# A change to a kernel

A Trainium2 kernel in raw Bass for eight cores. Each change is traced through the code before it is run; then its result is given, and at the end why.

## The inputs

From the reference program:

~~~python
D_MODEL = 1024
BATCH = 8
SEQ = 4096
DEPTH = 1
HEAD_DIM = 64
GRID_W = 64
NA_HEADS = 8
NA_WIN_ROWS = 8
NA_WIN_COLS = 16
NA_QBLOCK_COLS = 16
NA_KBLOCK_COLS = 32
DIL_GROUPS = ((128, 1), (512, 4), (2048, 16))
DIL_HEADS_PER_GROUP = 4
DIL_HEADS = DIL_HEADS_PER_GROUP * len(DIL_GROUPS)
NA_WIDTH = NA_HEADS * HEAD_DIM
DIL_WIDTH = DIL_HEADS * HEAD_DIM
DIL_OUT_WIDTH = DIL_HEADS_PER_GROUP * HEAD_DIM
IN_WIDTHS = (NA_WIDTH, NA_WIDTH, NA_WIDTH, DIL_WIDTH, DIL_WIDTH, DIL_WIDTH, D_MODEL, D_MODEL)
IN_WIDTH = sum(IN_WIDTHS)
D_FF = 4 * D_MODEL
PLE_DIM = 256
ROPE_THETA = 10000.0
RMS_EPS = 1e-6
NEG_INF = -1e30
def setup_inputs(seed: int = 0) -> dict:
    key = jax.random.key(seed)
    ks = jax.random.split(key, 20)
    f32 = jnp.float32
    def nrm(k, shape, fan_in):
        return jax.random.normal(k, shape, f32) * (fan_in ** -0.5)
    def gain(k, shape):
        return 1.0 + 0.01 * jax.random.normal(k, shape, f32)
    return {
        "x": jax.random.normal(ks[0], (BATCH, SEQ, D_MODEL), f32),
        "p": jax.random.normal(ks[1], (DEPTH, BATCH, SEQ, PLE_DIM), f32),
        "positions": (jnp.arange(SEQ, dtype=jnp.int32)[None, :]
                      + jax.random.randint(ks[2], (BATCH, 1), 0, 1024, dtype=jnp.int32)),
        "g_mix": gain(ks[3], (DEPTH, D_MODEL)),
        "w_in": nrm(ks[4], (DEPTH, D_MODEL, IN_WIDTH), D_MODEL),
        "rpb": 0.02 * jax.random.normal(ks[5], (DEPTH, NA_HEADS, 2 * NA_WIN_ROWS - 1, 2 * NA_WIN_COLS - 1), f32),
        "w_branch_na": nrm(ks[6], (DEPTH, NA_WIDTH, D_MODEL), NA_WIDTH),
        "w_branch_dil": nrm(ks[7], (DEPTH, DIL_OUT_WIDTH, D_MODEL), DIL_OUT_WIDTH),
        "w_out": nrm(ks[8], (DEPTH, D_MODEL, D_MODEL), D_MODEL),
        "g_mlp": gain(ks[9], (DEPTH, D_MODEL)),
        "w_up": nrm(ks[10], (DEPTH, D_MODEL, D_FF), D_MODEL),
        "w_down": nrm(ks[11], (DEPTH, D_FF, D_MODEL), D_FF),
        "g_ple": gain(ks[12], (DEPTH, D_MODEL)),
        "w_ple_gate": nrm(ks[13], (DEPTH, D_MODEL, D_MODEL), D_MODEL),
        "w_ple_proj": nrm(ks[14], (DEPTH, PLE_DIM, D_MODEL), PLE_DIM),
        "g_final": gain(ks[15], (D_MODEL,)),
    }
~~~

## The kernel

This version passes the check below. Parts that the changes do not touch are left out, as marked.

~~~python
import numpy as np
import ml_dtypes
from contextlib import ExitStack
import concourse.bass as bass
import concourse.mybir as mybir
from concourse.bass_utils import run_bass_kernel_spmd
F32 = mybir.dt.float32
BF16 = mybir.dt.bfloat16
I32 = mybir.dt.int32
ALU = mybir.AluOpType
AF = mybir.ActivationFunctionType
SEQ = 4096
# ... lines 13 to 15 left out
PI_SAFE = 3.1415925
TWO_PI = 6.283185307179586
CW1 = 6.28125
CW2 = TWO_PI - CW1
DILS = (1, 4, 16)
DIL_ORDER = (2, 1, 0)
NA_TAB = 736
N_NA = 32
# ... lines 24 to 30 stand in the diff
ENGINES = ("pe", "act", "dve", "pool", "sp")
class Sem:
    def __init__(self, handle, at):
        self.handle, self.n, self.at = handle, 0, at
    def up(self, *keys, by=1):
        self.n += by
        for k in keys:
            self.at[k] = (self.handle, self.n)
        return self.handle
class Waiter:
    def __init__(self, e, at):
        self.e, self.at, self.seen = e, at, {}
    def wait_ge(self, *key):
        if key not in self.at:
            return
        sem, n = self.at[key]
        if self.seen.get(sem.num, 0) < n:
            self.e.wait_ge(sem, n)
            self.seen[sem.num] = n
class Ring:
    def __init__(self, name, count, at):
        self.name, self.count, self.at, self.n, self.last = name, count, at, 0, {}
    def take(self, w, *value):
        i = self.n % self.count
        self.n += 1
        if i in self.last:
            w.wait_ge("free", self.name, *self.last[i])
        self.last[i] = value
        self.at["held", self.name, value] = i
        return i
    def held(self, *value):
        return self.at.get(("held", self.name, value), 0)
def _blk(w):
    K, N = w.shape
    return np.ascontiguousarray(w.reshape(K // 128, 128, N // 128, 128).transpose(2, 1, 0, 3))
def _prep_shared(inp):
# ... lines 67 to 81 stand in the diff
        wN[pi] = w_in[:, cols].reshape(8, 128, 256).transpose(1, 0, 2)
    sh["wN"] = wN.reshape(4, 128, 8 * 256)
    sh["wNV"] = np.ascontiguousarray(w_in[:, 1024:1536].reshape(8, 128, 512).transpose(1, 0, 2).reshape(128, 4096))
# ... lines 85 to 89 left out
    def rows(w, s, hf):
# ... lines 91 to 108 left out
    tab = np.empty((8, 128, 4, NA_TAB), f32)
    for i in range(4):
        kc = (8 + 16 * i + np.arange(16)) % 64 if i < 3 else np.concatenate([np.arange(8), np.arange(56, 64)])
        qc = 16 * i + np.arange(32) if i < 3 else np.concatenate([np.arange(16), np.arange(48, 64)])
        cs = np.clip(qc - 8, 0, 48)[None, :]
# ... lines 114 to 127 left out
    half = 32
    invf = (f32(10000.0) ** (-(np.arange(half, dtype=f32)) / f32(half))).astype(f32)
    cst = np.zeros((128, 4), f32)
# ... lines 131 to 173 left out
def unit(dc):
    u = dc // 8
    return u, u // 3, DIL_ORDER[u % 3], dc % 8
def spread(ap, d, n):
    if d == 1:
        return ap[:, 512 * n:512 * n + 512]
    if d == 4:
        return ap.rearrange("p (j r) -> p r j", r=4)[:, n // 2, 512 * (n % 2):512 * (n % 2) + 512]
    return ap.rearrange("p (j r) -> p r j", r=16)[:, 2 * n:2 * n + 2, :]
def build_program(at):
    nc = bass.Bass("TRN2", target_bir_lowering=False)
    def din(name, shape, dt):
        return nc.dram_tensor(name, list(shape), dt, kind="ExternalInput").ap()
    x_d = din("x", [SEQ, D], F32)
    p_d = din("p", [SEQ, 256], F32)
    pos_d = din("pos", [1, SEQ], I32)
# ... lines 190 to 196 stand in the diff
    wA_d = din("wA", [128, 4096], F32)
    wB_d = din("wB", [128, 2048], F32)
    wPP_d = din("wPP", [128, 2048], F32)
    grows_d = din("grows", [4, D], F32)
    rpbx_d = din("rpbx", [8, 128, 4 * NA_TAB], F32)
    out_d = nc.dram_tensor("out", [SEQ, D], F32, kind="ExternalOutput").ap()
    wSb_d = nc.dram_tensor("wSb", [N_LOADS, 128, 4096], BF16).ap()
# ... lines 204 to 210 stand in the diff
        def sb(stack, name, shape, dt):
            return stack.enter_context(nc.sbuf_tensor("s_" + name, list(shape), dt))
        def sem(name):
            return Sem(es.enter_context(nc.semaphore(name)), at)
        banks = [es.enter_context(nc.psum_tensor(f"bank{i}", [128, 512], F32)) for i in range(8)]
        ptr_b = banks[7][:, :].bitcast(BF16)
        identb = sb(es, "identb", [128, 128], BF16)
        cst = sb(es, "cst", [128, 4], F32)
        dmask = sb(es, "dmask", [128, 1024], BF16)
        mhalf = sb(es, "mhalf", [128, 1], F32)
        with ExitStack() as mix:
            aT = sb(mix, "aT", [128, 8, SEQ], BF16)
# ... lines 223 to 225 left out
            with ExitStack() as phn:
                bias0 = sb(phn, "bias0", [128, 2, 4, NA_TAB], F32)
                wv = sb(phn, "wv", [128, 8, 512], BF16)
                vst = [sb(phn, f"vst{i}", [128, 4, 4, 192], BF16) for i in range(2)]
# ... lines 230 to 238 left out
                pad = sb(phn, "bias_pad", [128, 2 * 4 * NA_TAB], F32)
                wqk = [sb(phn, f"wqk{i}", [128, 8, 256], BF16) for i in range(2)]
# ... lines 241 to 263 stand in the diff
        wA = sb(es, "wA", [128, 4, 1024], BF16)
        wB = sb(es, "wB", [128, 2, 1024], BF16)
# ... lines 266 to 281 left out
        const_in = sem("const_in")
        pos_in = sem("pos_in")
        x_in = [sem(f"x_in{i}") for i in range(3)]
        wqk_in = [sem(f"wqk_in{i}") for i in range(2)]
        wv_in = sem("wv_in")
        bias_in = [sem(f"bias_in{i}") for i in range(2)]
# ... lines 288 to 297 stand in the diff
        aT_out = sem("aT_out")
        aTg_in = sem("aTg_in")
        yg_in = sem("yg_in")
        pb_in = sem("pb_in")
        h_in = [sem(f"h_in{i}") for i in range(2)]
        grow_in = sem("grow_in")
        out_done = sem("out_done")
        pe_done = sem("pe_done")
        act_done = sem("act_done")
        dve_done = sem("dve_done")
        pool_done = sem("pool_done")
# ... lines 309 to 317 left out
        ptr = Ring("PT", 4, at)
        osr = [Ring(f"os{i}", 2, at) for i in range(2)]
        rcr = Ring("recip", 2, at)
# ... lines 321 to 328 stand in the diff
        ps = Ring("ps", 7, at)
        psT = Ring("psT", 1, at)
        cnr = Ring("cn", 2, at)
# ... lines 332 to 335 left out
        def sp_program():
# ... lines 337 to 341 left out
            e.dma_start(out=dmask[:], in_=dmask_d[:, :]).then_inc(const_in.up(("const",), by=16), 16)
            def load_norm_x(t):
                if t < NT:
                    i = xr.take(w, t)
                    e.dma_start(out=xb[i][:], in_=x_d[t * 128:(t + 1) * 128, :]).then_inc(x_in[i].up(("x", t), by=16), 16)
            def keep_aT(f):
                for j in range(4):
                    w.wait_ge("aT", 4 * f + j)
# ... lines 350 to 368 stand in the diff
                        w.wait_ge("biased", 32 * (p - 2) + 31, hi)
                if p == 1:
                    for j in range(2):
                        w.wait_ge("an", NT - 1 - j)
                        w.wait_ge("square", NT - 1 - j)
                        w.wait_ge("free", "an", NT - 1 - j)
                for hi in range(2):
                    e.dma_start(out=bias[p % 2][:, hi], in_=rpbx_d[2 * p + hi].rearrange("p (i c) -> p i c", i=4)).then_inc(
                        bias_in[p % 2].up(("bias", p), by=16), 16)
# ... lines 378 to 387 left out
            def keep_y(*value):
                if value[0] == "na":
                    ft, n = divmod(value[1], 8)
                else:
                    _, P, _, n = unit(value[1])
# ... lines 393 to 396 left out
                e.dma_start(out=y_d[n][:, ft, :], in_=yst[i][:]).then_inc(yst_out[i].up(("free", "yst") + value, by=16), 16)
            def load_cs(dc):
                if dc < N_DIL:
# ... lines 400 to 460 stand in the diff
                w.wait_ge("end", 3, en)
            w.wait_ge("aT_kept", NG - 1)
# ... lines 463 to 465 left out
            e.dma_start(out=grow[:], in_=grows_d[1:4, :].partition_broadcast(128)).then_inc(grow_in.up(("grow",), by=16), 16)
# ... lines 467 to 505 left out
        def pool_program():
            e = nc.gpsimd
            w = Waiter(e, at)
            e.memset(mhalf[:], -0.5).then_inc(pool_done.up(("mhalf",)), 1)
# ... lines 510 to 517 stand in the diff
                if t < NT:
                    w.wait_ge("square", t)
                    e.tensor_scalar(out=ss[:, t:t + 1], in0=ss[:, t:t + 1], scalar1=1e-6, scalar2=None, op0=ALU.add).then_inc(
# ... lines 521 to 525 left out
            def scale_y(value, src):
# ... lines 527 to 529 left out
                for hi in range(2):
                    rows = slice(64 * hi, 64 * hi + 64)
                    keys = [("y", *value, hi), ("free", f"os{hi}", *value)]
# ... lines 533 to 536 left out
                    e.tensor_tensor(out=yst[i][rows, :], in0=src[hi][rows, :], in1=recip[j][rows, :], op=ALU.mult).then_inc(
                        pool_done.up(*keys), 1)
                settle()
            def convert(l):
                e.dma_start(out=wSb_d[l], in_=wS_d[l]).then_inc(conv_in.up(("conv", l), by=16), 16)
            def load_wdl(u):
                if u < 6:
# ... lines 544 to 562 stand in the diff
                    for j in range(4):
                        w.wait_ge("aT", 4 * n + j)
                src = aT[:, :, n * 512:(n + 1) * 512].rearrange("p k (r c) -> p k r c", r=8)
                dst = aTb[abk.held(n)][:, :, i, :].rearrange("p k (r c) -> p k r c", r=8)
                if i < 3:
                    e.tensor_copy(out=dst, in_=src[:, :, :, 8 + 16 * i:24 + 16 * i]).then_inc(pool_done.up(("aTb", n, i)), 1)
                else:
                    e.tensor_copy(out=dst[:, :, :, 0:8], in_=src[:, :, :, 0:8]).then_inc(pool_done.up(), 1)
# ... lines 571 to 576 stand in the diff
                        norm_rstd(4 * (m + 1) + i + 2)
# ... lines 578 to 582 left out
                if m in (8, 16):
                    w.wait_ge("proj_end", m // 8 - 1)
                    e.dma_start(out=wqk[(m // 8 + 1) % 2][:], in_=wN_d[m // 8 + 1].rearrange("p (k n) -> p k n", k=8)).then_inc(
                        wqk_in[(m // 8 + 1) % 2].up(("wqk", m // 8 + 1), by=16), 16)
                if 8 <= m < 32 and m % 2 == 1:
                    convert((m - 9) // 2)
# ... lines 589 to 607 stand in the diff
                    convert(23)
                if dc >= DLAG + 2 and unit(dc - DLAG - 2)[2] == 0:
                    _, _, _, n = unit(dc - DLAG - 2)
# ... lines 611 to 614 left out
            e.dma_start(out=wA[:], in_=wA_d.rearrange("p (k n) -> p k n", k=4)).then_inc(wpost_in[0].up(("wA",), by=16), 16)
# ... lines 616 to 633 left out
                    e.tensor_tensor(out=mxT[:, c, :], in0=mm_[mmr.held("na", g, c)][:], in1=mm_[mmr.held("dl", g, c)][:], op=ALU.add).then_inc(
                        pool_done.up(("mxT", g, c), ("free", "mm", "na", g, c), ("free", "mm", "dl", g, c)), 1)
# ... lines 636 to 659 left out
        def pe_program():
# ... lines 661 to 717 left out
            def na_pv(s_):
# ... lines 719 to 728 left out
                for hi in range(2):
# ... lines 730 to 745 left out
                    if keys:
                        m.then_inc(pe_done.up(*keys), 1)
            def dproj(half, dc):
                u, P, g, n = unit(dc)
# ... lines 750 to 756 stand in the diff
                u, P, g, n = unit(dc)
# ... lines 758 to 791 stand in the diff
                u, P, g, n = unit(dc)
                first, width, pieces = dil_pieces(g, n, hs)
# ... lines 794 to 800 left out
                for hi in range(2):
                    bk = banks[OB + ob.held("dil", dc, hi)]
# ... lines 803 to 819 left out
            for m in range(N_NA + NLAG + 1):
                for i in range(4):
# ... lines 822 to 831 left out
                    if m < 7:
# ... lines 833 to 851 stand in the diff
            for en in ("act", "dve", "pool"):
# ... lines 853 to 857 left out
            def transposes(key, kind, g, tt):
                psT.take(w, key, g, tt)
                w.wait_ge("cn", kind, g, tt)
                src = cn[cnr.held(kind, g, tt)]
# ... lines 862 to 900 left out
            def up(g):
                for fc in range(32):
                    wu, l = slot("U", g, fc // 4, "p (o k j) -> p o k j", o=4, k=8)
                    bk = banks[ps.take(w, "up", g, fc)]
                    for tt in range(4):
                        w.wait_ge("cT", "c", g, tt)
                    for kc in range(8):
                        m = e.matmul(bk[:, :], lhsT=wu[:, fc % 4, kc, :], rhs=cT[:, kc, :], start=(kc == 0), stop=(kc == 7))
                    m.then_inc(pe_done.up(("up", g, fc), ("slot_read", l), ("up_end", g)), 1)
# ... lines 910 to 968 left out
        def act_program():
# ... lines 970 to 993 left out
            def na_exp(s_):
                c, i = divmod(s_, 4)
                first, width, pieces = na_pieces(c % 8)
                j = ptr.take(w, "na", s_)
                w.wait_ge("biased", s_, 0)
                w.wait_ge("biased", s_, 1)
                e.activation(out=PT[j][:, :, 0:width], in_=bz[bzr.held(s_)][:, :, 0:width], func=AF.Exp).then_inc(
# ... lines 1001 to 1008 stand in the diff
            def reciprocal(value, src, ready):
                i = rcr.take(w, *value)
                for hi in (1, 0):
                    w.wait_ge(*ready, hi)
                    e.activation(out=recip[i][64 * hi:64 * hi + 64, :], in_=src[hi][64 - 64 * hi:128 - 64 * hi, :], func=AF.Ln).then_inc(
# ... lines 1014 to 1031 stand in the diff
                if dc < 6:
                    w.wait_ge("vd_ones", dc)
                e.copy(out=vd[i][:, :, :].rearrange("p b (g j) -> p b g j", g=3)[:, :, 0:3:2, :],
                       in_=banks[PJ + pj.held("dV", dc)][:, :].rearrange("p (b h j) -> p b h j", b=4, h=2)).then_inc(
                    act_done.up(("vd", dc), ("free", "pj", "dV", dc)), 1)
            def dil_exp(x):
                dc, hs = divmod(x, 2)
                u, P, g, n = unit(dc)
                first, width, pieces = dil_pieces(g, n, hs)
# ... lines 1041 to 1061 left out
            for m in range(N_NA + NLAG + 1):
                for i in range(4):
# ... lines 1064 to 1072 left out
                    if m < 7:
                        if i % 2:
                            norm_out(4 * (m + 1) + i)
# ... lines 1076 to 1094 stand in the diff
                    if hs == 0 and 0 <= a - 1 < N_DIL and unit(a - 1)[2] == 0:
                        n = unit(a - 1)[3]
# ... lines 1097 to 1171 left out
        def dve_program():
# ... lines 1173 to 1195 left out
            def v_out_(n, i):
                w.wait_ge("projV", n, i)
                w.wait_ge("vst_ones", n % 2)
                w.wait_ge("V_kept", n - 2)
# ... lines 1200 to 1202 left out
            def na_bias(s_):
                c, i = divmod(s_, 4)
                p, n = divmod(c, 8)
# ... lines 1206 to 1213 stand in the diff
                                           in1=bias[p % 2][:, hi, i, first:first + width], op0=ALU.mult, op1=ALU.add).then_inc(
                        dve_done.up(("biased", s_, hi), ("free", "sc", "na", s_, hi)), 1)
            def na_out(c):
                i = osr[0].take(w, "na", c)
# ... lines 1218 to 1246 stand in the diff
                src = banks[PJ + pj.held("AB", dc, half)]
                w.wait_ge("dproj", dc, half)
                w.wait_ge("cs", dc)
                e.tensor_tensor(out=tt_[i][:, 0, :], in0=src[:, :], in1=cs[j][:, 0, :], op=ALU.mult).then_inc(dve_done.up(), 1)
                keys = [("t", dc, half), ("free", "pj", "AB", dc, half)]
# ... lines 1252 to 1254 left out
            def dil_mask(x):
                dc, hs = divmod(x, 2)
                u, P, g, n = unit(dc)
                first, width, pieces = dil_pieces(g, n, hs)
# ... lines 1259 to 1263 left out
            def add_acc(dc):
                u, P, g, n = unit(dc)
                for hi in range(2):
# ... lines 1267 to 1269 left out
                    e.tensor_tensor(out=a, in0=banks[OB + ob.held("dil", dc, hi)][:, :], in1=a, op=ALU.add).then_inc(
# ... lines 1271 to 1274 left out
                if t in (1, 3):
                    norm_out(t - 1)
# ... lines 1277 to 1286 stand in the diff
                        v_out_(m - 1, i)
                    if m < 7:
                        norm(4 * (m + 1) + i + 1)
                        if i % 2 == 0:
# ... lines 1291 to 1302 stand in the diff
                    a = dc - DLAG - 1
                    if hs == 1 and 0 <= a < N_DIL and unit(a)[2] != 2:
# ... lines 1305 to 1403 left out
    sh = _prep_shared(inputs)
    x = np.asarray(inputs["x"], np.float32)
    p = np.asarray(inputs["p"], np.float32)[0]
    pos = np.asarray(inputs["positions"], np.int32)
    if "nc" not in _CACHE:
        at = {}
# ... lines 1410 to 1421 left out
~~~

## The check

Each version is built for the chip and then run in the instruction-level simulator with its race detector on. The run must end, and the outputs must be finite and agree with the reference within bounds. A version can fail by a data race, a semaphore race, a deadlock, NaN or inf, wrong values, a read of memory that it has not written, or a refusal by the build. The simulator fills memory that was never written with NaN and refuses most reads of bytes that still belong to an earlier tile.

## Change 1, to the kernel above

~~~diff
--- before.py
+++ after.py
@@ -24,7 +24,8 @@
 N_DIL = 48
 LAG = 3
 NLAG = 3
-DLAG = 4
+DLAG = 10
+VLAG = 8
 N_LOADS = 24
 NSLOT = 7
 NG = 8
@@ -67,15 +68,17 @@
     f32 = np.float32
     w_in = np.asarray(inp["w_in"][0], f32)
     sh = {}
-    wD = np.empty((6, 128, 8, 384), f32)
+    wD = np.empty((6, 128, 8, 256), f32)
+    wDV = np.empty((6, 128, 8, 128), f32)
     for P in range(2):
         for k, g in enumerate(DIL_ORDER):
             h0 = 4 * g + 2 * P
             lo, hi = np.arange(32), 32 + np.arange(32)
             half = [np.concatenate([base + 64 * h + part for base in (1536, 2304) for h in (h0, h0 + 1)]) for part in (lo, hi)]
-            cols = np.concatenate(half + [3072 + 64 * h0 + np.arange(128)])
-            wD[3 * P + k] = w_in[:, cols].reshape(8, 128, 384).transpose(1, 0, 2)
-    sh["wD"] = wD.reshape(6, 128, 8 * 384)
+            wD[3 * P + k] = w_in[:, np.concatenate(half)].reshape(8, 128, 256).transpose(1, 0, 2)
+            wDV[3 * P + k] = w_in[:, 3072 + 64 * h0 + np.arange(128)].reshape(8, 128, 128).transpose(1, 0, 2)
+    sh["wD"] = wD.reshape(6, 128, 8 * 256)
+    sh["wDV"] = wDV.reshape(6, 128, 8 * 128)
     wN = np.empty((4, 128, 8, 256), f32)
     for pi in range(4):
         cols = np.concatenate([128 * pi + np.arange(128), 512 + 128 * pi + np.arange(128)])
@@ -190,7 +193,8 @@
     cst_d = din("cst", [128, 4], F32)
     identb_d = din("ident_bf", [128, 128], BF16)
     dmask_d = din("dmask", [128, 1024], BF16)
-    wD_d = din("wD", [6, 128, 3072], F32)
+    wD_d = din("wD", [6, 128, 2048], F32)
+    wDV_d = din("wDV", [6, 128, 1024], F32)
     wN_d = din("wN", [4, 128, 2048], F32)
     wNV_d = din("wNV", [128, 4096], F32)
     wS_d = din("wS", [N_LOADS, 128, 4096], F32)
@@ -204,7 +208,7 @@
     aT_d = nc.dram_tensor("aT_keep", [NG, 128, 8, 512], BF16).ap()
     y_d = nc.dram_tensor("y_keep", [NG, 128, 6, 512], BF16).ap()
     v_d = nc.dram_tensor("v_keep", [4, NG, 128, 768], BF16).ap()
-    cs_d = nc.dram_tensor("cs_keep", [3, 2, 32, SEQ], F32).ap()
+    cs_d = nc.dram_tensor("cs_keep", [2, 32, SEQ], F32).ap()
     order = slot_order()
     slot_no = {(p, g, i): l for l, (p, g, i, _) in enumerate(order)}
     with ExitStack() as es:
@@ -241,23 +245,24 @@
                 qT = [sb(phn, f"qT{i}", [128, 512], BF16) for i in range(4)]
                 kT = [sb(phn, f"kT{i}", [128, 4, 128], BF16) for i in range(5)]
                 vv = [sb(phn, f"vv{i}", [128, 4, 192], BF16) for i in range(4)]
-                with ExitStack() as phz:
-                    bz = [sb(phz, f"bz{i}", [128, 2, 480], F32) for i in range(2)]
-                    osb = [[sb(phz, f"osb{hi}_{i}", [128, 512], F32) for i in range(2)] for hi in range(2)]
-                with ExitStack() as pht:
-                    posi = sb(pht, "posi", [128, 512], I32)
-                    ang = sb(pht, "ang", [128, 512], F32)
-                    kf = sb(pht, "kf", [128, 512], F32)
-                    ki = sb(pht, "ki", [128, 512], I32)
-                    rc = sb(pht, "rc", [128, 512], F32)
-                    cst_out = [sb(pht, f"cso{i}", [128, 512], F32) for i in range(2)]
+                bz = [sb(phn, f"bz{i}", [128, 2, 480], F32) for i in range(2)]
+                osb = [[sb(phn, f"osb{hi}_{i}", [128, 512], F32) for i in range(2)] for hi in range(2)]
+            with ExitStack() as pht:
+                skip = sb(pht, "skip_bias0", [128, 2 * 4 * NA_TAB], F32)
+                posi = sb(pht, "posi", [128, 512], I32)
+                ang = [sb(pht, f"ang{i}", [128, 512], F32) for i in range(2)]
+                rc = [sb(pht, f"rc{i}", [128, 512], F32) for i in range(2)]
+                kf = sb(pht, "kf", [128, 512], F32)
+                ki = sb(pht, "ki", [128, 512], I32)
+                cst_out = [sb(pht, f"cso{i}", [128, 512], F32) for i in range(4)]
             with ExitStack() as phd:
-                wdl = [sb(phd, f"wdl{i}", [128, 8, 384], BF16) for i in range(2)]
+                wdl = [sb(phd, f"wdl{i}", [128, 8, 256], BF16) for i in range(2)]
+                wdv = [sb(phd, f"wdv{i}", [128, 8, 128], BF16) for i in range(2)]
                 cs = [sb(phd, f"cs{i}", [128, 2, 512], F32) for i in range(2)]
-                AB = [sb(phd, f"AB{i}", [128, 2, 512], BF16) for i in range(2)]
                 tt_ = [sb(phd, f"t{i}", [128, 2, 512], F32) for i in range(4)]
-                qd = [sb(phd, f"qd{i}", [128, 512], BF16) for i in range(6)]
-                kd = [sb(phd, f"kd{i}", [128, 512], BF16) for i in range(6)]
+                AB = sb(phd, "AB", [128, 2, SEQ], BF16)
+                qd = [sb(phd, f"qd{i}", [128, SEQ], BF16) for i in range(2)]
+                kd = [sb(phd, f"kd{i}", [128, SEQ], BF16) for i in range(2)]
                 vd = [sb(phd, f"vd{i}", [128, 4, 192], BF16) for i in range(6)]
                 acc = [sb(phd, f"acc{i}", [128, SEQ], F32) for i in range(2)]
         bias = [bias0, bias1]
@@ -288,10 +293,11 @@
         v_out = [sem(f"v_out{i}") for i in range(2)]
         vv_in = [sem(f"vv_in{i}") for i in range(4)]
         yst_out = [sem(f"yst_out{i}") for i in range(2)]
-        cso_out = [sem(f"cso_out{i}") for i in range(2)]
+        cso_out = sem("cso_out")
         wdl_in = [sem(f"wdl_in{i}") for i in range(2)]
+        wdv_in = [sem(f"wdv_in{i}") for i in range(2)]
         cs_in = [sem(f"cs_in{i}") for i in range(2)]
-        qkd_in = [sem(f"qkd_in{i}") for i in range(6)]
+        qkd_in = [sem(f"qkd_in{i}") for i in range(2)]
         wpost_in = [sem(f"wpost_in{i}") for i in range(3)]
         slot_in = [sem(f"slot_in{i}") for i in range(NSLOT)]
         conv_in = sem("conv_in")
@@ -321,8 +327,6 @@
         ysr = Ring("yst", 2, at)
         csr = Ring("cs", 2, at)
         tr_ = Ring("t", 4, at)
-        abr = Ring("AB", 2, at)
-        qkr = Ring("qkd", 6, at)
         vdr = Ring("vd", 6, at)
         abk = Ring("aTb", 2, at)
         SC, OB, PJ = 0, 3, 6
@@ -350,19 +354,18 @@
                 e.dma_start(out=aT_d[f], in_=aT[:, :, f * 512:(f + 1) * 512]).then_inc(aT_out.up(("aT_kept", f), by=16), 16)
             def load_pos(half):
                 w.wait_ge("pos_read", half - 1)
+                w.wait_ge("V_kept", 7)
+                w.wait_ge("projV", 7, 3)
                 for k in range(4):
                     e.dma_start(out=posi[32 * k:32 * k + 32, :],
                                 in_=pos_d[0:1, 1024 * k + 512 * half:1024 * k + 512 * half + 512].partition_broadcast(32)).then_inc(
                         pos_in.up(("pos", half), by=16), 16)
-            def keep_cs(half, k):
-                gi, tab = k // 2, k % 2
-                d = DILS[gi]
-                i = (6 * half + k) % 2
-                w.wait_ge("cso", half, k)
-                dst = cs_d[gi, tab].rearrange("f (r q h j) -> q h f r j", r=d, q=4, h=2)
+            def keep_cs(half, tab):
+                w.wait_ge("cso", half, tab)
+                dst = cs_d[tab].rearrange("f (q h j) -> q h f j", q=4, h=2)
                 for q in range(4):
-                    e.dma_start(out=dst[q, half], in_=cst_out[i][32 * q:32 * q + 32, :].rearrange("f (r j) -> f r j", r=d)).then_inc(
-                        cso_out[i].up(("cso_kept", half, k), by=16), 16)
+                    e.dma_start(out=dst[q, half], in_=cst_out[2 * half + tab][32 * q:32 * q + 32, :]).then_inc(
+                        cso_out.up(("cs_kept",), by=16), 16)
             def load_bias(p):
                 if p >= 2:
                     for hi in range(2):
@@ -400,61 +403,68 @@
                     _, _, g, n = unit(dc)
                     i = csr.take(w, dc)
                     w.wait_ge("biased", 32 * 2 + 31, 1)
-                    w.wait_ge("cso_kept", 1, 5)
-                    w.wait_ge("cso_kept", 1, 4)
+                    w.wait_ge("cs_kept")
                     for r in range(4):
-                        e.dma_start(out=cs[i][32 * r:32 * r + 32, :, :], in_=cs_d[g, :, :, 512 * n:512 * n + 512].rearrange("a f t -> f a t")).then_inc(
+                        e.dma_start(out=cs[i][32 * r:32 * r + 32, :, :], in_=cs_d[:, :, 512 * n:512 * n + 512].rearrange("a f t -> f a t")).then_inc(
                             cs_in[i].up(("cs", dc), by=16), 16)
-            def arrange(dc):
-                i = qkr.take(w, dc)
-                j = abr.held(dc)
+            def arrange(u, cols, key):
+                w.wait_ge("na_end")
+                w.wait_ge("biased", 4 * N_NA - 1, 1)
+                w.wait_ge("recip", "na", N_NA - 1)
+                w.wait_ge("att_end", u - 2)
+                for half in range(2):
+                    for hi in range(2):
+                        for k, dst in enumerate((qd[u % 2], kd[u % 2])):
+                            e.dma_start(out=dst[64 * hi + 32 * half:64 * hi + 32 * half + 32, cols],
+                                        in_=AB[64 * k + 32 * hi:64 * k + 32 * hi + 32, half, cols]).then_inc(
+                                qkd_in[u % 2].up(key, ("arranged", u), by=16), 16)
+            def arrange_after(dc):
+                u, P, g, n = unit(dc)
                 w.wait_ge("rot", dc, 0)
                 w.wait_ge("rot", dc, 1)
-                for half in range(2):
-                    for hi in range(2):
-                        for k, dst in enumerate((qd, kd)):
-                            e.dma_start(out=dst[i][64 * hi + 32 * half:64 * hi + 32 * half + 32, :],
-                                        in_=AB[j][64 * k + 32 * hi:64 * k + 32 * hi + 32, half, :]).then_inc(
-                                qkd_in[i].up(("qkd", dc), ("free", "AB", dc), by=16), 16)
+                if g == 0:
+                    arrange(u, slice(512 * n, 512 * n + 512), ("qkd", dc))
+                elif n == 7:
+                    arrange(u, slice(0, SEQ), ("qkd", dc))
             for t in range(3):
                 load_norm_x(t)
-            load_pos(0)
-            load_bias(0)
-            load_norm_x(3)
-            load_norm_x(4)
-            load_norm_x(5)
-            load_norm_x(6)
+            for t in range(3, 7):
+                load_norm_x(t)
             for m in range(N_NA + NLAG + 1):
                 if 2 <= m <= N_NA + 1:
                     load_v(m - 2)
                 if m < 7:
                     for j in range(4):
                         load_norm_x(4 * (m + 1) + j + 3)
-                    if m == 0:
-                        keep_aT(0)
-                    keep_aT(m + 1)
                 if m == 0:
-                    load_pos(1)
-                if m in (1, 2):
-                    for k in range(6):
-                        keep_cs(m - 1, k)
+                    load_bias(0)
                 if 1 <= m < 9:
                     keep_v(m - 1)
                 if m == 8:
                     load_bias(1)
+                if 8 <= m < 16:
+                    keep_aT(m - 8)
+                if m in (9, 11):
+                    load_pos((m - 9) // 2)
+                if m == 16:
+                    for half in range(2):
+                        for tab in range(2):
+                            keep_cs(half, tab)
                 if m in (12, 20):
                     load_bias(m // 8 + 1)
                 if m >= NLAG + 2:
                     keep_y("na", m - NLAG - 2)
-                if m >= 30:
-                    load_cs(m - 30)
+                if m in (N_NA - 2, N_NA - 1):
+                    load_cs(m - N_NA + 2)
                 if m >= N_NA:
-                    arrange(m - N_NA)
+                    load_cs(m - N_NA + 2)
             keep_y("na", N_NA - 1)
-            for dc in range(DLAG, N_DIL + DLAG + 2):
+            for dc in range(NLAG + 1):
+                arrange_after(dc)
+            for dc in range(NLAG + 1, N_DIL + DLAG + 2):
                 load_cs(dc + 2)
                 if dc < N_DIL:
-                    arrange(dc)
+                    arrange_after(dc)
                 if dc >= DLAG + 2 and unit(dc - DLAG - 2)[2] == 0:
                     keep_y("dil", dc - DLAG - 2)
             for en in ("pe", "act", "dve", "pool"):
@@ -510,8 +520,6 @@
             e.dma_start(out=wqk[0][:], in_=wN_d[0].rearrange("p (k n) -> p k n", k=8)).then_inc(wqk_in[0].up(("wqk", 0), by=16), 16)
             e.dma_start(out=wv[:], in_=wNV_d.rearrange("p (k n) -> p k n", k=8)).then_inc(wv_in.up(("wv",), by=16), 16)
             e.dma_start(out=wqk[1][:], in_=wN_d[1].rearrange("p (k n) -> p k n", k=8)).then_inc(wqk_in[1].up(("wqk", 1), by=16), 16)
-            for i in range(2):
-                e.memset(vst[i][:], 1.0).then_inc(pool_done.up(("vst_ones", i)), 1)
             def settle():
                 e.wait_ge(pool_done.handle, pool_done.n)
             def norm_rstd(t):
@@ -544,19 +552,35 @@
                     if u < 2:
                         w.wait_ge("biased", 32 * 2 + 31, 0)
                         w.wait_ge("biased", 32 * 2 + 31, 1)
-                    w.wait_ge("dproj_end", u - 2)
+                    else:
+                        w.wait_ge("dproj", 8 * u - 9, 1)
                     e.dma_start(out=wdl[u % 2][:], in_=wD_d[u].rearrange("p (k n) -> p k n", k=8)).then_inc(
                         wdl_in[u % 2].up(("wdl", u), by=16), 16)
+            def load_wdv(u):
+                if u < 6:
+                    if u >= 2:
+                        w.wait_ge("dprojV", 8 * u - 9)
+                    e.dma_start(out=wdv[u % 2][:], in_=wDV_d[u].rearrange("p (k n) -> p k n", k=8)).then_inc(
+                        wdv_in[u % 2].up(("wdv", u), by=16), 16)
             def rotate(dc):
-                i = abr.take(w, dc)
+                u, P, g, n = unit(dc)
+                d = DILS[g]
+                if n == 0:
+                    w.wait_ge("arranged", u - 1)
                 for half in range(2):
                     w.wait_ge("t", dc, 0)
                     w.wait_ge("t", dc, 1)
                     keys = [("rot", dc, half)]
                     if half:
                         keys += [("free", "t", dc, 0), ("free", "t", dc, 1)]
-                    e.tensor_tensor(out=AB[i][:, half, :], in0=tt_[tr_.held(dc, half)][:, 0, :], in1=tt_[tr_.held(dc, 1 - half)][:, 1, :],
-                                    op=ALU.add if half else ALU.subtract).then_inc(pool_done.up(*keys), 1)
+                    a, b = tt_[tr_.held(dc, half)][:, 0, :], tt_[tr_.held(dc, 1 - half)][:, 1, :]
+                    o = AB[:, half, :]
+                    if d == 1:
+                        o = o[:, 512 * n:512 * n + 512]
+                    else:
+                        o = o.rearrange("p (r j) -> p r j", r=d)[:, :, 512 // d * n:512 // d * (n + 1)]
+                        a, b = a.rearrange("p (j r) -> p r j", r=d), b.rearrange("p (j r) -> p r j", r=d)
+                    e.tensor_tensor(out=o, in0=a, in1=b, op=ALU.add if half else ALU.subtract).then_inc(pool_done.up(*keys), 1)
             def block_tokens(n, i):
                 if i == 0:
                     abk.take(w, n)
@@ -571,6 +595,8 @@
                     e.tensor_copy(out=dst[:, :, :, 8:16], in_=src[:, :, :, 56:64]).then_inc(pool_done.up(("aTb", n, i)), 1)
             for t in range(6):
                 norm_rstd(t)
+            for i in range(2):
+                e.memset(vst[i][:], 1.0).then_inc(pool_done.up(("vst_ones", i)), 1)
             for m in range(N_NA + NLAG + 1):
                 for i in range(4):
                     if m < 7:
@@ -589,19 +615,21 @@
                 if m == 29:
                     load_wdl(0)
                     load_wdl(1)
-                if m == N_NA - 1:
-                    for i in range(4):
-                        e.memset(vd[i][:], 1.0).then_inc(pool_done.up(("vd_ones", i)), 1)
+                    load_wdv(0)
+                    load_wdv(1)
                 if m >= N_NA:
                     rotate(m - N_NA)
             w.wait_ge("biased", 4 * N_NA - 1, 1)
-            for i in (4, 5):
+            w.wait_ge("na_end")
+            for i in range(6):
                 e.memset(vd[i][:], 1.0).then_inc(pool_done.up(("vd_ones", i)), 1)
-            for dc in range(DLAG, N_DIL + DLAG + 2):
+            for dc in range(NLAG + 1, N_DIL + DLAG + 2):
                 if dc < N_DIL:
                     rotate(dc)
-                    if dc % 8 == 1:
+                    if dc % 8 == 1 and dc > 8:
                         load_wdl(dc // 8 + 1)
+                    if dc % 8 == 1 and dc > 16:
+                        load_wdv(dc // 8)
                     if dc % 4 == 3:
                         convert(11 + dc // 4)
                 if dc == N_DIL:
@@ -750,7 +778,7 @@
                 bk = banks[PJ + pj.take(w, "AB", dc, half)]
                 w.wait_ge("wdl", u)
                 for kc in range(8):
-                    m = e.matmul(bk[:, :], lhsT=wdl[u % 2][:, kc, 128 * half:128 * half + 128], rhs=spread(aT[:, kc, :], DILS[g], n),
+                    m = e.matmul(bk[:, :], lhsT=wdl[u % 2][:, kc, 128 * half:128 * half + 128], rhs=aT[:, kc, 512 * n:512 * n + 512],
                                  start=(kc == 0), stop=(kc == 7))
                 m.then_inc(pe_done.up(("dproj", dc, half)), 1)
             def dproj_v(dc):
@@ -758,34 +786,33 @@
                 d = DILS[g]
                 bps = SEQ // d // 128
                 bk = banks[PJ + pj.take(w, "dV", dc)]
-                w.wait_ge("wdl", u)
+                w.wait_ge("wdv", u)
                 for b4 in range(4):
                     nb = 4 * n + b4
                     sl = tsl(nb // bps + d * (nb % bps) * 128, 128, d)
                     for kc in range(8):
-                        m = e.matmul(bk[:, b4 * 128:(b4 + 1) * 128], lhsT=aT[:, kc, sl], rhs=wdl[u % 2][:, kc, 256:384],
+                        m = e.matmul(bk[:, b4 * 128:(b4 + 1) * 128], lhsT=aT[:, kc, sl], rhs=wdv[u % 2][:, kc, :],
                                      start=(kc == 0), stop=(kc == 7))
-                m.then_inc(pe_done.up(("dprojV", dc), ("dproj_end", u)), 1)
+                m.then_inc(pe_done.up(("dprojV", dc)), 1)
             def dil_scores(x):
                 dc, hs = divmod(x, 2)
                 u, P, g, n = unit(dc)
                 first, width, pieces = dil_pieces(g, n, hs)
                 bk = [banks[SC + sc.take(w, "dil", x, hi)] for hi in range(2)]
-                w.wait_ge("qkd", dc)
-                for kb in sorted({kb // 4 for _, kb, _, _ in pieces}):
-                    w.wait_ge("qkd", 8 * u + kb)
+                if g == 0:
+                    for k in range(max(n - 1, 0), min(n + 2, 8)):
+                        w.wait_ge("qkd", 8 * u + k)
+                else:
+                    w.wait_ge("qkd", 8 * u + 7)
                 for (c0, kb, q0, nq) in pieces:
                     for hi in range(2):
                         rows = slice(64 * hi, 64 * hi + 64)
-                        m = e.matmul(bk[hi][:, c0:c0 + nq], lhsT=kd[qkr.held(8 * u + kb // 4)][rows, 128 * (kb % 4):128 * (kb % 4) + 128],
-                                     rhs=qd[qkr.held(dc)][rows, q0:q0 + nq], start=True, stop=True, skip_group_check=True)
+                        m = e.matmul(bk[hi][:, c0:c0 + nq], lhsT=kd[u % 2][rows, 128 * kb:128 * kb + 128],
+                                     rhs=qd[u % 2][rows, 512 * n + q0:512 * n + q0 + nq], start=True, stop=True, skip_group_check=True)
                         if (c0, kb) == pieces[-1][0:2]:
                             keys = [("dil_score", x, hi)]
-                            if hs and hi:
-                                if n > 0:
-                                    keys.append(("free", "qkd", dc - 1))
-                                if n == 7:
-                                    keys.append(("free", "qkd", dc))
+                            if hs and hi and n == 7:
+                                keys.append(("att_end", u))
                             m.then_inc(pe_done.up(*keys), 1)
             def dil_pv(x):
                 dc, hs = divmod(x, 2)
@@ -833,19 +860,17 @@
                         transpose_norm(4 * (m + 1) + i)
                     if m >= N_NA and i < 2:
                         dproj(i, m - N_NA)
-                    if m >= N_NA and i == 2:
-                        dproj_v(m - N_NA)
                     if 0 <= s_ - LAG < 4 * N_NA:
                         na_pv(s_ - LAG)
-            for dc in range(DLAG, N_DIL + DLAG + 1):
+            for dc in range(NLAG + 1, N_DIL + DLAG + 1):
                 for hs in range(2):
                     x = 2 * (dc - DLAG) + hs
-                    if x < 2 * N_DIL:
+                    if 0 <= x < 2 * N_DIL:
                         dil_scores(x)
                     if dc < N_DIL:
                         dproj(hs, dc)
-                        if hs:
-                            dproj_v(dc)
+                    if hs and 0 <= dc - VLAG < N_DIL:
+                        dproj_v(dc - VLAG)
                     if 0 <= x - 2 < 2 * N_DIL:
                         dil_pv(x - 2)
             ended(3, "pe", pe_done)
@@ -1001,8 +1026,6 @@
                     act_done.up(("na_exp", s_), ("free", "bz", s_)), 1)
             def na_out(c):
                 i = osr[1].take(w, "na", c)
-                w.wait_ge("cso_kept", 1, 4)
-                w.wait_ge("cso_kept", 1, 5)
                 w.wait_ge("na_out", c, 1)
                 e.copy(out=osb[1][i][:], in_=banks[OB + ob.held("na", c, 1)][:, :]).then_inc(
                     act_done.up(("osb", c, 1), ("free", "ob", "na", c, 1)), 1)
@@ -1014,18 +1037,13 @@
                         act_done.up(("lnsum", *value, hi)), 1)
                 w.wait_ge("lnsum", *value, 0)
                 e.activation(out=recip[i][:], in_=recip[i][:], func=AF.Exp, scale=-1.0).then_inc(act_done.up(("recip",) + value), 1)
-            def tables(half):
-                for k in range(6):
-                    gi, tab = k // 2, k % 2
-                    n_ = 6 * half + k
+            def tables():
+                for half in range(2):
                     w.wait_ge("angs", half)
                     w.wait_ge("rcs", half)
-                    if n_ >= 2:
-                        w.wait_ge("cso_kept", (n_ - 2) // 6, (n_ - 2) % 6)
-                    src = (rc, ang)[tab]
-                    e.activation(out=cst_out[n_ % 2][:].rearrange("p (r j) -> p r j", r=DILS[gi]),
-                                 in_=src[:].rearrange("p (j r) -> p r j", r=DILS[gi]), func=AF.Sin).then_inc(
-                        act_done.up(("cso", half, k)), 1)
+                    for tab in range(2):
+                        e.activation(out=cst_out[2 * half + tab][:], in_=(rc, ang)[tab][half][:], func=AF.Sin).then_inc(
+                            act_done.up(("cso", half, tab)), 1)
             def dv_out(dc):
                 i = vdr.take(w, dc)
                 w.wait_ge("dprojV", dc)
@@ -1076,19 +1094,17 @@
                         norm_square(4 * (m + 1) + i + 2)
                     if 8 <= m < N_NA and i == 3:
                         q_out(m)
-                    if m >= N_NA and i == 2:
-                        dv_out(m - N_NA)
                     if i == 3 and m >= NLAG + 1:
                         reciprocal(("na", m - NLAG - 1), [osb[hi][osr[hi].held("na", m - NLAG - 1)] for hi in range(2)], ("osb", m - NLAG - 1))
-                if m in (1, 2):
-                    tables(m - 1)
-            for dc in range(DLAG, N_DIL + DLAG + 2):
+                if m == 15:
+                    tables()
+            for dc in range(NLAG + 1, N_DIL + DLAG + 2):
                 for hs in range(2):
                     x = 2 * (dc - DLAG) + hs
-                    if x < 2 * N_DIL:
+                    if 0 <= x < 2 * N_DIL:
                         dil_exp(x)
-                    if hs == 1 and dc < N_DIL:
-                        dv_out(dc)
+                    if hs == 1 and 0 <= dc - VLAG < N_DIL:
+                        dv_out(dc - VLAG)
                     a = dc - DLAG - 1
                     if hs == 1 and 0 <= a < N_DIL and unit(a)[2] == 2:
                         first_acc(a)
@@ -1206,8 +1222,6 @@
                 first, width, pieces = na_pieces(n)
                 j = bzr.take(w, s_)
                 w.wait_ge("bias", p)
-                w.wait_ge("cso_kept", 1, 4)
-                w.wait_ge("cso_kept", 1, 5)
                 for hi in range(2):
                     w.wait_ge("na_score", s_, hi)
                     e.scalar_tensor_tensor(out=bz[j][:, hi, 0:width], in0=banks[SC + sc.held("na", s_, hi)][:, 0:width], scalar=0.125,
@@ -1218,29 +1232,42 @@
                 w.wait_ge("na_out", c, 0)
                 e.tensor_copy(out=osb[0][i][:], in_=banks[OB + ob.held("na", c, 0)][:, :]).then_inc(
                     dve_done.up(("osb", c, 0), ("free", "ob", "na", c, 0)), 1)
-            def angles(half):
-                w.wait_ge("pos", half)
-                w.wait_ge("cso", half - 1, 5)
-                e.tensor_copy(out=ang[:], in_=posi[:]).then_inc(dve_done.up(("ang0", half), ("pos_read", half)), 1)
-                w.wait_ge("ang0", half)
-                e.tensor_scalar(out=ang[:], in0=ang[:], scalar1=cst[:, 0:1], scalar2=None, op0=ALU.mult).then_inc(dve_done.up(("ang1", half)), 1)
-                w.wait_ge("ang1", half)
-                e.tensor_scalar(out=ki[:], in0=ang[:], scalar1=float(1.0 / TWO_PI), scalar2=None, op0=ALU.mult).then_inc(dve_done.up(("ki", half)), 1)
-                w.wait_ge("ki", half)
-                e.tensor_copy(out=kf[:], in_=ki[:]).then_inc(dve_done.up(("kf", half)), 1)
-                w.wait_ge("kf", half)
-                e.scalar_tensor_tensor(out=ang[:], in0=kf[:], scalar=-CW1, in1=ang[:], op0=ALU.mult, op1=ALU.add).then_inc(dve_done.up(("ang2", half)), 1)
-                w.wait_ge("ang2", half)
-                e.scalar_tensor_tensor(out=ang[:], in0=kf[:], scalar=-CW2, in1=ang[:], op0=ALU.mult, op1=ALU.add).then_inc(dve_done.up(("ang3", half)), 1)
-                w.wait_ge("ang3", half)
-                e.tensor_scalar(out=rc[:], in0=ang[:], scalar1=float(np.pi / 2), scalar2=None, op0=ALU.add).then_inc(dve_done.up(("rc0", half)), 1)
-                w.wait_ge("rc0", half)
-                e.tensor_scalar(out=kf[:], in0=rc[:], scalar1=float(np.pi), scalar2=-TWO_PI, op0=ALU.is_gt, op1=ALU.mult).then_inc(dve_done.up(("kf2", half)), 1)
-                w.wait_ge("kf2", half)
-                e.tensor_tensor(out=rc[:], in0=rc[:], in1=kf[:], op=ALU.add).then_inc(dve_done.up(("rc1", half)), 1)
-                w.wait_ge("rc1", half)
-                e.tensor_scalar(out=rc[:], in0=rc[:], scalar1=PI_SAFE, scalar2=-PI_SAFE, op0=ALU.min, op1=ALU.max).then_inc(dve_done.up(("rcs", half)), 1)
-                e.tensor_scalar(out=ang[:], in0=ang[:], scalar1=PI_SAFE, scalar2=-PI_SAFE, op0=ALU.min, op1=ALU.max).then_inc(dve_done.up(("angs", half)), 1)
+            def angles(half, step):
+                a, r = ang[half], rc[half]
+                if step == 0:
+                    w.wait_ge("pos", half)
+                    w.wait_ge("V_kept", 7)
+                    w.wait_ge("projV", 7, 3)
+                    e.tensor_copy(out=a[:], in_=posi[:]).then_inc(dve_done.up(("ang0", half), ("pos_read", half)), 1)
+                if step == 1:
+                    w.wait_ge("ang0", half)
+                    e.tensor_scalar(out=a[:], in0=a[:], scalar1=cst[:, 0:1], scalar2=None, op0=ALU.mult).then_inc(dve_done.up(("ang1", half)), 1)
+                if step == 2:
+                    w.wait_ge("ang1", half)
+                    e.tensor_scalar(out=ki[:], in0=a[:], scalar1=float(1.0 / TWO_PI), scalar2=None, op0=ALU.mult).then_inc(dve_done.up(("ki", half)), 1)
+                if step == 3:
+                    w.wait_ge("ki", half)
+                    e.tensor_copy(out=kf[:], in_=ki[:]).then_inc(dve_done.up(("kf", half)), 1)
+                if step == 4:
+                    w.wait_ge("kf", half)
+                    e.scalar_tensor_tensor(out=a[:], in0=kf[:], scalar=-CW1, in1=a[:], op0=ALU.mult, op1=ALU.add).then_inc(dve_done.up(("ang2", half)), 1)
+                if step == 5:
+                    w.wait_ge("ang2", half)
+                    e.scalar_tensor_tensor(out=a[:], in0=kf[:], scalar=-CW2, in1=a[:], op0=ALU.mult, op1=ALU.add).then_inc(dve_done.up(("ang3", half)), 1)
+                if step == 6:
+                    w.wait_ge("ang3", half)
+                    e.tensor_scalar(out=r[:], in0=a[:], scalar1=float(np.pi / 2), scalar2=None, op0=ALU.add).then_inc(dve_done.up(("rc0", half)), 1)
+                if step == 7:
+                    w.wait_ge("rc0", half)
+                    e.tensor_scalar(out=kf[:], in0=r[:], scalar1=float(np.pi), scalar2=-TWO_PI, op0=ALU.is_gt, op1=ALU.mult).then_inc(dve_done.up(("kf2", half)), 1)
+                if step == 8:
+                    w.wait_ge("kf2", half)
+                    e.tensor_tensor(out=r[:], in0=r[:], in1=kf[:], op=ALU.add).then_inc(dve_done.up(("rc1", half)), 1)
+                if step == 9:
+                    w.wait_ge("rc1", half)
+                    e.tensor_scalar(out=r[:], in0=r[:], scalar1=PI_SAFE, scalar2=-PI_SAFE, op0=ALU.min, op1=ALU.max).then_inc(dve_done.up(("rcs", half)), 1)
+                if step == 10:
+                    e.tensor_scalar(out=a[:], in0=a[:], scalar1=PI_SAFE, scalar2=-PI_SAFE, op0=ALU.min, op1=ALU.max).then_inc(dve_done.up(("angs", half)), 1)
             def rotary(dc, half):
                 i = tr_.take(w, dc, half)
                 j = csr.held(dc)
@@ -1277,10 +1304,12 @@
             for m in range(N_NA + NLAG + 1):
                 for i in range(4):
                     s_ = 4 * (m - NLAG) + i
+                    if i == 3 and m >= NLAG + 1:
+                        na_out(m - NLAG - 1)
                     if 0 <= s_ < 4 * N_NA:
                         na_bias(s_)
-                    if i == 3 and m >= NLAG + 1:
-                        na_out(m - NLAG - 1)
+                    if 10 <= m < 16:
+                        angles((m - 10) // 3, 4 * ((m - 10) % 3) + i)
                     if m < N_NA and i == (0 if m < 8 else 1):
                         k_out(m)
                     if 1 <= m < 9 and i % 2:
@@ -1291,12 +1320,10 @@
                             norm_out(4 * (m + 1) + i)
                     if m >= N_NA and i < 2:
                         rotary(m - N_NA, i)
-                if m in (0, 1):
-                    angles(m)
-            for dc in range(DLAG, N_DIL + DLAG + 1):
+            for dc in range(NLAG + 1, N_DIL + DLAG + 1):
                 for hs in range(2):
                     x = 2 * (dc - DLAG) + hs
-                    if x < 2 * N_DIL:
+                    if 0 <= x < 2 * N_DIL:
                         dil_mask(x)
                     if dc < N_DIL:
                         rotary(dc, hs)
~~~

### Trace

1. The hunks in order.
- Constants: DLAG 4 to 10, new VLAG 8.
- Weights: wD is cut to 256 columns, and the V part moves to a new wDV input.
- cs_keep becomes one natural-order table [2, 32, SEQ].
- SBUF: bz and osb join phn. pht lies over wv and vst behind `skip_bias0`. In phd, AB, qd and kd now span SEQ, and wdv is new.
- Semaphores: cso_out becomes one, wdv_in[2] is new, qkd_in goes from 6 to 2. The rings AB and qkd go.
- SP: load_pos, keep_aT and keep_cs move later; arrange works per unit, or per 512 columns for g == 0.
- Pool: load_wdv, a strided rotate, memsets moved.
- PE: natural-order projection, V delayed by VLAG, scores on the whole kd/qd.
- ACT and DVE: `tables()` at m 15, angles in steps over m 10 to 15, na_out before na_bias.

2. Space, in bytes per partition. phd: wdl 8192, wdv 4096, cs 8192, tt_ 16384, AB 16384, qd 16384, kd 16384, vd 9216, acc 32768; sum 128000. With aT 65536 and the printed constants (about 2324) this is 195860 of about 212,800. Lines 223 to 225 are left out, so the full total cannot be formed; about 17 KB remains for them. No refusal is shown.

3. Overlay of pht. Relative to the start of phn, bias0 ends at 23552, wv at 31744, vst0 at 37888, vst1 at 44032. posi starts at 23552, ang at 25600, rc at 29696, kf at 33792, ki at 35840, and cst_out covers 37888 to 46080, which is 2048 past vst. What follows vst is in left-out lines. The former code DMAed into qd/kd (40960 to 53248) at m 32 and memset vd[0..3] up to 59392 at m 31, both before the last `biased`; only vd[4], vd[5] waited for it. Two aTb buffers of 8192 would end at 60416, which fits that pattern. On that reading cst_out[3] touches only aTb, and `w.wait_ge("projV", 7, 3)` covers its V reads.

4. Does `V_kept` 7 cover vst0, on the other v_out semaphore? DMA completion is not FIFO per issuing engine. load_v(6) runs on SP at m 8, before load_pos(0) at m 9, and must read what keep_v(6) wrote; its wait is in left-out lines. DVE follows through `w.wait_ge("pos", half)`. No fault is shown.

5. Angles and tables. Half 0 runs steps 0 to 11 in m 10 to 12, half 1 in m 13 to 15. load_pos(1) waits `pos_read` 0, so pos_in 64 cannot be met by the second set. keep_cs issues 16 DMAs, and the sole key `cs_kept` ends at 256; a wait for the full total is unambiguous. Row q, half h, column j is token 1024q + 512h + j, as loaded by load_pos.

6. Rotate. For d = 16, n = 0 the output view is [128, 16, 32] of AB, and the inputs are viewed `p (j r) -> p r j` as [128, 16, 32]. The position is r·256 + 32n + j, the order the former spread gave. The operands are SBUF only, legal on GpSimd. Rotate(8) waits `arranged` 0 before AB is reused. Closed.

7. Old owners of phd. wdl, wdv and cs lie in bias0, covered by the waits on biased 95 (load_wdv follows load_wdl's waits in Pool order). qd, kd and vd start after biased 127, hence after the last scores on PE. `na_end` has no printed producer, and Waiter returns on a missing key; yet biased 127 already follows all projections and qT/kT reads. acc reaches bz and osb: SP waits for y of NA 31 before arrange(0), and PE's first dilated score waits for that. Closed on this layout.

8. Deadlock? arrange(2) at SP dc 16 waits `att_end` 0, from scores x = 15 at PE dc 17, hs 1. cs 16 and 17 are loaded earlier, rotate(16) needs only arranged 1 (SP dc 15), and PE's dproj(0, 17) needs rotary 16. No cycle. wdv(2) loads at Pool dc 17 and is needed at PE dc 24. dv_out(b) needs the slot of b-6, whose last reader is three steps behind. Closed.

9. qkd_in now. Units 0, 2, 4 share qkd_in[0]. Unit 0 adds 8 DMAs × 16 = 128, all under one key. Unit 2 has g = 0: each of dc 16 to 23 issues
`arrange(u, slice(512 * n, 512 * n + 512), ("qkd", dc))`,
again 128 per call. Targets: ("qkd", 16) = 256, 17 = 384, 18 = 512, up to 23 = 1152.

10. Is arrange(17) held until arrange(16) has landed, or until PE has waited for it? arrange waits na_end, biased, recip and att_end 0; arrange_after adds only rot(17). None names qkd 16. `rotate` waits `arranged` only at n == 0. So SP may issue dc 17 and 18 while the DMAs of dc 16 are in flight, all incrementing the same semaphore.

11. The waits are partial. For unit 2, n = 0, dil_scores(32) runs at PE dc 26 and waits `for k in range(max(n - 1, 0), min(n + 2, 8))`, that is, 256 and 384. By then the DMAs of a later group can be outstanding. The Trainium skill's DMA page states that completion is not FIFO per issuing engine, and that two DMAs in flight on one semaphore let a wait pass before the earlier one has fully landed. So such a total can be reached with increments of a later group while a copy of an earlier one is pending. A middle trip, n = 4, waits 896 with up to 1152 in flight: the same. The last trip, n = 7, needs all 1152 and is sound.

12. Could an ordering come from elsewhere? PE's wait at 256 happens after SP may have issued all eight groups, since what SP needs of PE there is att_end 0 and, through rot, the projections up to dc 23, plus pj and t back-pressure that does not involve qkd. Nothing closes it. The former code used one qkd_in per ring slot, retaken after its reader freed it. Unit 5 on qkd_in[1] repeats the fault.

13. Weighing. Space, overlays, rotation order and slot counts hold as far as printed. The shared counter with intermediate targets is the one fault: different DMA increments can satisfy the same PE wait. Its consequence would be a read of qd/kd before landing, but the ambiguous wait is met first. Forecast: a semaphore race at the qkd_in waits of a g == 0 unit.

Verdict before the run: it fails with a semaphore race (chance of passing: 14 in 100).

### Result

The version failed with a semaphore race.

~~~text
SemaphoreRace: PE (I-12734) waits for semaphore $126 qkd_in1 >= 1024, which can be met by SP (I-846) (incremented it to 912), SP (I-847) (incremented it to 928), SP (I-848) (incremented it to 944), SP (I-849) (incremented it to 960), SP (I-850) (incremented it to 976), SP (I-851) (incremented it to 992), SP (I-852) (incremented it to 1008), SP (I-853) (incremented it to 1024) and also by SP (I-866) (incremented it to 1168), SP (I-867) (incremented it to 1184), SP (I-868) (incremented it to 1200), SP (I-869) (incremented it to 1216), SP (I-870) (incremented it to 1232), SP (I-871) (incremented it to 1248), SP (I-872) (incremented it to 1264), SP (I-873) (incremented it to 1280): on hardware the wait may pass after either.
~~~

## Trying a fix

Steps 10 to 12 found it. On qkd_in1, units 1 and 3 total 256, so 1024 is ("qkd", 45): SP I-846 to I-853. I-866 to I-873, up to 1280, are dc 47's copies, which nothing orders after dc 45's. The repair tried here supplies that order for each g == 0 group.

~~~diff
--- before.py
+++ after.py
@@ -424,4 +424,6 @@
                 w.wait_ge("rot", dc, 1)
                 if g == 0:
+                    if n:
+                        w.wait_ge("qkd", dc - 1)
                     arrange(u, slice(512 * n, 512 * n + 512), ("qkd", dc))
                 elif n == 7:
~~~

SP now issues a group's eight copies only after the previous group's full count, so every later increment is ordered after those that PE's wait counted, in units 2 and 5 alike. Unit 5 begins behind att_end 3, after unit 3's wait. SP waits only for copies already issued, so no cycle arises, and no space or semaphore is added. The remaining risk is a second fault in left-out lines or overlays that this message hid. Chance of passing: 82 in 100.

The patched version passed the check.

The pass confirms that group order on the shared semaphore removes the race; the patched version was not run on a chip. The patch cures the fault. It gives up the overlap between a g == 0 unit's groups, and SP's later transfers queue behind each wait; one semaphore per group would keep both.

## Why change 1 failed

The rule is the message's: a wait must not be reachable by different increments that nothing orders. The Trainium skill's DMA page adds that two DMAs in flight on one semaphore let a wait pass early. On a chip PE could thus read `kd` bytes that have not landed; not run. The original kernel had one semaphore per `qkr` slot, retaken only after its reader freed it.

The trace in hindsight. Step 9 decided it, with step 10's missing wait. The reported unit is 5, which step 12 gives only as a repeat; no unit 6 exists whose `rotate` would wait for `arranged` 5.

Step 11 is false in "A middle trip, n = 4, waits 896 with up to 1152 in flight: the same". For unit 2 that trip is PE dc 30, behind `dproj` 29. The `pj` and `t` rings (pj's count is not printed; two likely) put it after `rotate(24)`, which waits for `arranged` 2, all 1152. Step 12's "Nothing closes it" overlooks that wait for unit 2's later waits; its first ones, at 256 and 384, stand behind `cs` 25, which SP loads after dc 22's copies, and the run passed them too. Step 8's "three steps behind" is two if, as the `qkd` waits suggest, a block's last reader is the next dc: `dil_pv` of dc b-5 runs at PE dc b+6 and `dv_out(b)` at ACT dc b+8. Its conclusion stands.

The patched version orders unit 2's groups too; the failed run, which stopped only at unit 5's wait, had accepted them unordered. Steps 2, 3, 4 and 7 leaned on left-out lines. The patched version keeps the same layout and overlays, and its pass bears these steps out in the simulator.

To carry over. When several DMA groups in flight share one semaphore and a reader waits on intermediate totals, check that every increment the wait does not count is ordered after the wait, or after the increments that it counts. Issuing each group only after the previous one on that semaphore has landed is one way to get this. Check the last unit separately, where a later stage's wait may no longer exist.
